# A change to a kernel

A Trainium2 kernel in Tile. Each change is traced through the code before it is run; then its result is given, and at the end why.

## The inputs

From the reference program:

~~~python
D_MODEL = 1024
BATCH = 1
SEQ = 256
DEPTH = 2
HEAD_DIM = 64
A_Q_HEADS = 8
A_KV_HEADS = 2
A_BLOCK = 128
WINDOW = 128
ROPE_THETA = 10000.0
B_HEADS = 8
GRID_W = 64
NA_MAX_KH = 8
NA_KW = 16
NA_QBLOCK_W = 16
NA_SPAN_W = 2 * NA_KW
A_Q_DIM = A_Q_HEADS * HEAD_DIM
A_KV_DIM = A_KV_HEADS * HEAD_DIM
B_DIM = B_HEADS * HEAD_DIM
ATTN_IN = A_Q_DIM + 2 * A_KV_DIM + 3 * B_DIM
ATTN_OUT = A_Q_DIM + B_DIM
SSM_D_INNER = 2 * D_MODEL
SSM_HEAD_DIM = 64
SSM_HEADS = SSM_D_INNER // SSM_HEAD_DIM
SSM_GROUPS = 8
SSM_STATE = 128
SSM_CONV = 5
SSM_CHUNK = 128
SSM_CONV_DIM = SSM_D_INNER + 2 * SSM_GROUPS * SSM_STATE
SSM_IN = SSM_D_INNER + SSM_CONV_DIM + 2 * SSM_HEADS
D_FF = 4 * D_MODEL
DN_ALPHA = (2 * DEPTH) ** 0.25
DN_BETA = (8 * DEPTH) ** -0.25
LN_EPS = 1e-5
RMS_EPS = 1e-5
NEG_INF = -1e30
N_ATTN_LAYERS = (DEPTH + 1) // 2
N_SSM_LAYERS = DEPTH // 2
EPS = 1e-6
BLOCK_Q = 128
RET_HEADS = 4
RET_DK = 64
RET_DV = 128
RET_CHUNK = 128
FOX_HEADS = 4
FOX_DH = 128
MLA_HEADS = 4
def setup_inputs(seed=0):
    out = dict(first_inputs(seed))
    for name, value in second_inputs(seed + 1).items():
        if name != "x":
            out[name + "_2"] = value
    return out
def setup_inputs(seed=0):
    import zlib
    import numpy as np
    out = dict(_drawn_inputs(seed))
    spreads = {}
    factors = {'attn_sink': 8.0,
     'attn_rpb': 5.934,
     'ssm_conv_b': 3.34,
     'ssm_D': 3.925,
     'mla_q_norm_g_2': 8.0,
     'mla_kv_norm_g_2': 5.379,
     'gate_b_2': 8.0,
     'router_grp_b_2': 5.941,
     'router_exp_b_2': 8.0}
    for name, (base, spread) in spreads.items():
        noise = np.random.default_rng([zlib.crc32(name.encode()), seed]).standard_normal(out[name].shape)
        drawn = base * np.exp(spread * noise) if base else spread * noise
        out[name] = __import__('jax').numpy.asarray(drawn.astype(out[name].dtype))
    for name, factor in factors.items():
        out[name] = (out[name] * factor).astype(out[name].dtype)
    return out
~~~

## The kernel

This version passes the check below. Parts that the changes do not touch are left out, as marked.

~~~python
import math
from contextlib import ExitStack, nullcontext
import numpy as np
import concourse.bass as bass
import concourse.tile as tile
from concourse import mybir
F32 = mybir.dt.float32
FR = mybir.dt.float32r
I32 = mybir.dt.int32
AF = mybir.ActivationFunctionType
OP = mybir.AluOpType
PSUM = bass.MemoryType.PSUM
T, D, DEPTH = 256, 1024, 2
AHEAD = 60
ALPHA = (2 * DEPTH) ** 0.25
NEG = -1e30
def f32(a):
    return a.bitcast(F32)
class Job:
    def __init__(self, src, nk, ncol, nsplit):
        self.src, self.nk, self.ncol, self.nsplit = src, nk, ncol, nsplit
        self.raw = None
class Half:
    def __init__(self, job, i):
        self.job, self.i = job, i
        self.hi = self.lo = None
def rows(w, k0, nk, c0, ncol, nsplit=2):
    src = w[k0 * 128:(k0 + nk) * 128, c0:c0 + ncol].rearrange("(k p) n -> p k n", p=128)
    return Job(src, nk, ncol, nsplit)
def cols(w, nk, parts, nsplit=2):
    src = [w[0:nk * 128, c0:c0 + n].rearrange("(k p) n -> p k n", p=128) for c0, n in parts]
    return Job(src, nk, sum(n for _, n in parts), nsplit)
class Stream:
    def __init__(self, K, raw_bufs, split_bufs, lag=0):
        self.K, self.RB, self.RS, self.lag = K, raw_bufs, split_bufs, lag
# ... lines 36 to 42 stand in the diff
            for i in range(j.nsplit):
                self.halves.append(Half(j, i))
    def _dmas(self):
        while self.n_dma < len(self.jobs) and self.live < self.RB:
            j = self.jobs[self.n_dma]
            raw = self.K.ring.tile([128, 2048], F32, name="raw", tag="raw", bufs=self.RB)
            j.raw = raw[:, :j.nk * j.ncol].rearrange("p (k n) -> p k n", k=j.nk)
            if isinstance(j.src, list):
                c = 0
                for a in j.src:
                    n = a.shape[2]
                    self.K.nc.sync.dma_start(j.raw[:, :, c:c + n], a)
                    c += n
            else:
                self.K.nc.sync.dma_start(j.raw, j.src)
            self.live += 1
            self.n_dma += 1
    def _split(self):
        h = self.halves[self.n_split]
        j = h.job
        nc = self.K.nc
        size = j.nk * j.ncol // j.nsplit
        hi = self.K.ring.tile([128, 1024], FR, name="hi", tag="hi", bufs=self.RS)
# ... lines 66 to 72 stand in the diff
            h.hi = hi[:, :size].rearrange("p (k n) -> p k n", k=kk)
            h.lo = lo[:, :size].rearrange("p (k n) -> p k n", k=kk)
        else:
            h.hi, h.lo = hi[:, None, :size], lo[:, None, :size]
        self.n_split += 1
        if h.i == j.nsplit - 1:
            self.live -= 1
    def pump(self, lag=None):
        lag = self.lag if lag is None else lag
        self._dmas()
        while self.n_split < len(self.halves) and self.n_split < self.n_done + self.RS - lag:
            if self.halves[self.n_split].job.raw is None:
                break
            self._split()
            self._dmas()
    def get(self, n):
        while self.n_split < self.n_taken + n:
            self._dmas()
            assert self.n_split < self.n_done + self.RS
            self._split()
        g = self.halves[self.n_taken:self.n_taken + n]
        self.n_taken += n
        self.pump()
        return g
    def done(self, n):
        self.n_done += n
        self.pump()
class Kern:
    def __init__(self, ctx, tc, ins, raw_bufs=4, split_bufs=8):
        self.ctx, self.tc, self.nc, self.I = ctx, tc, tc.nc, ins
        self.ring = ctx.enter_context(tc.tile_pool(name="ring", bufs=1, reuse_waits="tile"))
        self.cst = ctx.enter_context(tc.tile_pool(name="cst", bufs=1, reuse_waits="tile"))
        self.xp = ctx.enter_context(tc.tile_pool(name="xp", bufs=1, reuse_waits="tile"))
        self.rp = ctx.enter_context(tc.tile_pool(name="rows", bufs=1, reuse_waits="tile"))
        self.tp = ctx.enter_context(tc.tile_pool(name="tail", bufs=1, reuse_waits="tile"))
        self.ps = ctx.enter_context(tc.tile_pool(name="ps", bufs=1, space=PSUM))
        self.ready = {}
        self.last = None
        self.ws = Stream(self, raw_bufs, split_bufs)
        self.sides = []
    def side(self, gen, per_tick=1.0):
        self.sides.append([gen, per_tick, 0.0])
    def tick(self):
        for s in list(self.sides):
            s[2] += s[1]
            while s[2] >= 1.0:
                s[2] -= 1.0
                try:
                    next(s[0])
                except StopIteration:
                    self.sides.remove(s)
                    break
    def drain(self):
        while self.sides:
            for s in list(self.sides):
                try:
                    next(s[0])
                except StopIteration:
                    self.sides.remove(s)
    def acc(self):
        return self.ps.tile([128, 512], F32, name="acc", tag="acc", bufs=4)
    def acc2(self):
        return self.pb([128, 512], tag="pb2")
    def pb(self, shape, tag="pb", bufs=2):
        n = int(np.prod(shape[1:]))
        t = self.ps.tile([128, 512], F32, name=tag, tag=tag, bufs=bufs)[:shape[0], :n]
        if len(shape) == 3:
            t = t.rearrange("p (a b) -> p a b", a=shape[1])
        elif len(shape) == 4:
            t = t.rearrange("p (a b c) -> p a b c", a=shape[1], b=shape[2])
        return t
    def mm3(self, P, ah, al, bh, bl, start, stop):
        nc = self.nc
        nc.tensor.matmul(P, ah, bh, start=start, stop=False)
        nc.tensor.matmul(P, ah, bl, start=False, stop=False)
        nc.tensor.matmul(P, al, bh, start=False, stop=stop)
# ... lines 149 to 163 left out
    def dense_a(self, xT, nh, Ps, k0=0, start=True, stop=True, toks=(0, 1), view=None, ticks=True):
        k = k0
        for i in range(nh):
            h, = self.ws.get(1)
            self.a_half(h, xT, k, Ps, toks, start and i == 0, stop and i == nh - 1, view)
            k += h.hi.shape[1]
            self.ws.done(1)
            if ticks:
                self.tick()
    def dense_a_skew(self, xT, nh, Ps, k0, start, after, before=None, hold=False):
        hs = self.ws.get(nh)
        for t in range(2):
            if before is not None:
                before(t)
            for c in range(len(Ps[t])):
                k = k0
                for i, h in enumerate(hs):
# ... lines 181 to 186 left out
        elif r is None:
            self.ws.done(nh)
        else:
            self.last = r
            with self.tc.issue_after(r):
                self.ws.done(nh)
# ... lines 193 to 202 left out
    def b_halves(self, xT, hs, Ps, k):
        for i, h in enumerate(hs):
            self.b_half(h, xT, k, Ps, i == 0, i == len(hs) - 1)
            k += h.hi.shape[1]
    def dense_b(self, xT, nh, Ps, k0=0, ticks=True):
        k = k0
        for i in range(nh):
            h, = self.ws.get(1)
            self.b_half(h, xT, k, Ps, i == 0, i == nh - 1)
            k += h.hi.shape[1]
            self.ws.done(1)
            if ticks:
                self.tick()
    def tsplit(self, src, dst, tok, k0, nk, scale=None):
        nc = self.nc
        dh, dl = dst
        ts = slice(tok * 128, tok * 128 + 128)
        for c in range(0, nk, 4):
# ... lines 221 to 225 left out
            if scale is None:
                nc.scalar.activation(dh[:, o, ts], P, AF.Copy)
                nc.vector.tensor_tensor(dl[:, o, ts], P, f32(dh[:, o, ts]), OP.subtract)
            else:
                nc.scalar.activation(dh[:, o, ts], P, AF.Copy, scale=scale)
                nc.vector.scalar_tensor_tensor(dl[:, o, ts], P, scale, f32(dh[:, o, ts]), op0=OP.mult, op1=OP.subtract)
    def pair(self, pool, nk, name, bufs=None, n=T):
# ... lines 233 to 235 left out
        return self.tc.high_priority(offset=n) if t == 0 else nullcontext()
    def place(self, pool, *tags):
        for name, kb, bufs, dt in tags:
            pool.tile([128, int(kb * 256)], dt, name=name, tag=name, bufs=bufs)
    def load_row(self, pool, src, n, name, tag=None, eng=None):
        t = pool.tile([128, n], F32, name=name, tag=tag or name)
        (eng or self.nc.sync).dma_start(t, bass.AP(tensor=src.tensor, offset=src.offset, ap=[[0, 128], [1, n]]))
        return t
    def row(self, src):
        t = self.rp.tile([128, D], F32, name="row", tag="row", bufs=3)
# ... lines 246 to 255 left out
    def rstd(self, var, eps, name="rstd"):
# ... lines 257 to 260 left out
        self.pow = nc.gpsimd.tensor_tensor(r[:, :n], r[:, :n], self.mhalf[:, :n], OP.pow).ins
        return r
    def layer_norm_tok(self, tok, P, g, b):
        nc = self.nc
        y = self.x[:, tok]
# ... lines 266 to 273 left out
        for c in range(2):
            s = slice(c * 512, c * 512 + 512)
            nc.vector.scalar_tensor_tensor(y[:, s], y[:, s], ag[:, 0:1], g[:, s], op0=OP.subtract, op1=OP.mult)
            i = nc.vector.scalar_tensor_tensor(y[:, s], y[:, s], r[:, 0:1], b[:, s], op0=OP.mult, op1=OP.add)
        return i.ins
# ... lines 279 to 293 left out
    c["slot"] = np.broadcast_to(np.tile(np.arange(1, 65), 2)[None], (128, 128))
# ... lines 295 to 309 left out
def np_dmask():
    lg = np.log1p(-np.exp2(-5.0 - np.arange(4)))
    m, n = np.arange(128)[:, None], np.arange(256)[None, :]
    d = np.where(n >= m, np.exp(lg[:, None, None] * np.maximum(n - m, 0)), 0.0) * 0.125
# ... lines 314 to 339 left out
def rope(K, pool, dst, src, tok, nh, cos, sin, tag="rope"):
# ... lines 341 to 345 left out
    nc.vector.tensor_tensor(dst[:, :, 0:32], a[:, :, 0:32], b[:, :, 32:64], OP.add)
    nc.vector.tensor_tensor(dst[:, :, 32:64], a[:, :, 32:64], b[:, :, 0:32], OP.add)
def softmax_heads(K, pool, heads, scale, o_dst):
    nc = K.nc
    pend = []
    def scores(h):
        qk, bias, sink, v = heads[h]
        S = K.pb([128, 2, 256], tag="pb2", bufs=2)
# ... lines 354 to 371 left out
    def trans(s):
        PT = K.pb([128, 2, 2, 128])
        for kb in range(2):
            for qt in range(2):
                nc.tensor.transpose(PT[:, kb, qt], s[:, qt, kb * 128:kb * 128 + 128], K.ident)
        pT = pool.tile([128, 2, 2, 128], F32, name="smT", tag="smT", bufs=2)
        nc.scalar.activation(pT, PT, AF.Copy)
# ... lines 379 to 399 left out
def attn_layer(K):
    nc, tc, I, ws = K.nc, K.tc, K.I, K.ws
    with ExitStack() as ctx:
# ... lines 403 to 415 left out
        Pq = [[K.acc()], [K.acc()]]
# ... lines 417 to 423 left out
        Ps = [[K.acc()[:, :256]], [K.acc()[:, :256]]]
# ... lines 425 to 433 left out
        def side_a():
# ... lines 435 to 445 left out
            for h in range(8):
                gq, r = divmod(h, 4)
                ps = slice(gq * 64, gq * 64 + 64)
                heads.append(([(qaT[ps, r], kaT[ps])], win.rearrange("p (t k) -> p t k", t=2),
# ... lines 450 to 455 left out
        for dst, sc in ((qbT, 0.125), (kbT, 1.0)):
            P2 = [K.acc().rearrange("p (a b) -> p a b", a=2) for _ in range(2)]
            K.dense_b(xT, 4, [(P2[f // 2][:, f % 2], f * 128, f % 2 == 0) for f in range(4)])
            for f in range(2):
                nc.scalar.activation(dst[:, 2 * f:2 * f + 2], P2[f], AF.Copy, scale=sc)
        Ps = [[K.acc()], [K.acc()]]
# ... lines 462 to 465 left out
        def side_b():
            heads = []
            for h in range(8):
# ... lines 469 to 472 left out
                heads.append(([(qbT[ps, h // 2], kbT[ps, h // 2])], nab[:, h % 2], None, vb[:, :, h * 64:h * 64 + 64]))
# ... lines 474 to 479 left out
        A = [[K.acc(), K.acc()] for t in range(2)]
# ... lines 481 to 486 left out
def mlp_layer(K, l):
    nc, tc, I, ws = K.nc, K.tc, K.I, K.ws
    with ExitStack() as ctx:
# ... lines 490 to 492 left out
        A = [[K.acc(), K.acc()] for t in range(2)]
        hTs = {}
        def hid(f):
            hT = K.tail_pair() if f % 2 else K.pair(p, 4, "hT")
            P2 = [K.pb([128, 2, 256]), K.pb([128, 2, 256], tag="pb2")]
            K.dense_b(xT, 4, [(P2[i // 2][:, i % 2], i * 128, i % 2 == 0) for i in range(4)])
            for c in range(2):
# ... lines 500 to 503 left out
                nc.scalar.activation(hT[0][:, cs], r, AF.Square)
                nc.vector.tensor_tensor(q, r, r, OP.mult)
                nc.vector.tensor_tensor(hT[1][:, cs], q, f32(hT[0][:, cs]), OP.subtract)
            hTs[f] = hT
        hTs[0] = K.pair(p, 4, "hT")
        Ph = [[K.pb([128, 512], tag="pb2")] for _ in range(2)]
# ... lines 510 to 526 left out
        K.ready[0, 0] = [K.row(K.mod[0][1:2]), None]
    K.dense_a_skew(hTs[7], 4, A, 0, False, lambda t: K.layer_norm_tok(t, A[t], g, b))
def ssm_jobs(I):
# ... lines 530 to 532 left out
    for g in range(8):
        j += [rows(w, 0, 8, 2048 + g * 256, 256), cols(w, 8, [(4096 + g * 128, 128), (5120 + g * 128, 128)])]
        if g < 6:
            j.append(z(g + 2))
    return j + [rows(wo, k, 2, 0, 1024) for k in range(0, 16, 2)]
def log1p_exp(K, pool, v, n, name, tag=None):
# ... lines 539 to 554 left out
def ssm_layer(K):
    nc, tc, I, ws = K.nc, K.tc, K.I, K.ws
    with ExitStack() as ctx:
# ... lines 558 to 574 left out
        def z_tiles():
            zss.append(p.tile([128, 2, 256], F32, name="zs", tag="zs", bufs=3))
            return [[K.acc()[:, :256]], [K.acc()[:, :256]]]
        hs = ws.get(4)
        Pz = [z_tiles(), z_tiles()]
        for t in range(2):
            with K.early(t, AHEAD):
                K.tsplit(K.x[:, t], xT, t, 0, 8)
            for i, h in enumerate(hs):
                K.a_half(h, xT, i % 2 * 4, Pz[i // 2], (t,), i % 2 == 0, i % 2 == 1)
                if t == 1:
                    ws.done(1)
# ... lines 587 to 589 left out
        P = K.pb([128, 192])
# ... lines 591 to 596 left out
        P = K.acc()[:, :256]
# ... lines 598 to 600 left out
        P = K.pb([128, 2, 64])
# ... lines 602 to 611 left out
        P = K.pb([128, 3, 2, 32])
# ... lines 613 to 620 left out
        for t in range(2):
            nc.vector.tensor_tensor(wo[:, t], L[:, 2, t], L[:, t, t], OP.subtract)
# ... lines 623 to 629 left out
        nc.vector.tensor_tensor(Ls[:, :, 64:128], Lf, f32(Ls[:, :, 0:64]), OP.subtract)
        P = K.pb([128, 2, 128])
# ... lines 632 to 636 left out
        def conv(dst, P, c, pool_eng):
# ... lines 638 to 644 left out
            acc = p.tile([128, 256], F32, name="ca", tag="ca", bufs=3)
            nc.scalar.activation(acc, P, AF.Identity, scale=w(2), bias=bias)
            for j, d, e in ((0, slice(2, 256), slice(0, 254)), (1, slice(1, 256), slice(0, 255)),
                            (3, slice(0, 255), slice(1, 256)), (4, slice(0, 254), slice(2, 256))):
                if pool_eng:
# ... lines 650 to 652 left out
                    nc.gpsimd.tensor_tensor(acc[:, d], acc[:, d], tmp[:, :n], OP.add)
                else:
                    nc.vector.scalar_tensor_tensor(acc[:, d], u[:, e], w(j), acc[:, d], op0=OP.mult, op1=OP.add)
            th = p.tile([128, 256], F32, name="cth", tag="cth", bufs=2)
            nc.scalar.activation(th, acc, AF.Tanh, scale=0.5)
            nc.vector.scalar_tensor_tensor(dst, th, 1.0, acc, op0=OP.add, op1=OP.mult)
        def core(g, BT, CT, xsT, zs):
# ... lines 660 to 687 left out
            for d in range(2):
                for r in range(0, 4, 2):
                    R = K.pb([128, 2, 256], tag="pb2")
# ... lines 691 to 713 left out
            Y = K.pb([128, 2, 4, 64])
            for t in range(2):
                for h in range(4):
                    for d in range(2):
                        nc.tensor.matmul(Y[:, t, h], E[d][:, h, t], xw[:, d, t, h], start=(d == 0), stop=(d == 1))
            nc.vector.tensor_tensor(y, y, Y, OP.add)
# ... lines 720 to 728 left out
        for g in range(8):
            xsT = p.tile([128, 2, 256], F32, name="xsT", tag="xsT", bufs=2)
            P = K.acc().rearrange("p (a b) -> p a b", a=2)
# ... lines 732 to 736 left out
            P = K.acc().rearrange("p (a b) -> p a b", a=2)
# ... lines 738 to 746 left out
        A = [[K.acc(), K.acc()] for t in range(2)]
# ... lines 748 to 760 left out
def ada(K, p, l):
    nc, I = K.nc, K.I
    last = K.last
    loads, ws = [(j, k) for j in range(6) for k in range(8)], {}
    nxt = [0]
    def load():
        if nxt[0] < len(loads):
            j, k = loads[nxt[0]]
            w = ws[j, k] = p.tile([128, D], F32, name="adaw", tag="adaw", bufs=4)
# ... lines 770 to 773 left out
    for j in range(6):
        acc = p.tile([128, D], F32, name="adac", tag="adac", bufs=2)
        row = p.tile([128, D], F32, name="adar", tag="adar", bufs=1)
# ... lines 777 to 780 left out
        for k in range(8):
            w = ws.pop((j, k))
            with nullcontext() if last is None or j > 1 else K.tc.issue_after(last):
                if k == 0:
                    nc.vector.tensor_scalar(acc, w, K.cact[:, k:k + 1], None, op0=OP.mult)
                else:
                    nc.vector.scalar_tensor_tensor(acc, w, K.cact[:, k:k + 1], acc, op0=OP.mult, op1=OP.add)
            load()
            yield
        for c in range(2):
            P = K.acc2()
            nc.tensor.matmul(P[0:1], K.c["ones"][:, 0:1], acc[:, c * 512:c * 512 + 512], start=True, stop=True)
            nc.vector.tensor_tensor(row[0:1, c * 512:c * 512 + 512], P[0:1], row[0:1, c * 512:c * 512 + 512], OP.add)
        if j in (1, 4):
            nc.vector.scalar_tensor_tensor(row[0:1], row[0:1], 1.0, gain[0:1], op0=OP.add, op1=OP.mult)
        nc.sync.dma_start(K.mod[l][j:j + 1], row[0:1])
        yield
def ada_alone(K):
    with ExitStack() as ctx:
        p = ctx.enter_context(K.tc.tile_pool(name="adap", bufs=1, reuse_waits="tile"))
        for l in range(2):
            for _ in ada(K, p, l):
                pass
def setup2(K, p):
    nc, I = K.nc, K.I
    cr = p.tile([8, 128], F32, name="cr")
    nc.scalar.dma_start(cr, I["c_2"][0].rearrange("(k p) -> k p", p=128))
    pos = p.tile([128, 2], I32, name="pos")
    nc.scalar.dma_start(pos, I["positions_2"][0].rearrange("(t p) -> p t", p=128))
    th = p.tile([8, 128], F32, name="sth")
    nc.scalar.activation(th, cr, AF.Tanh, scale=0.5)
    nc.vector.scalar_tensor_tensor(cr, th, 1.0, cr, op0=OP.add, op1=OP.mult)
    P = K.pb([128, 8])
    nc.tensor.transpose(P, cr, K.ident[0:8, 0:8])
    K.cact = K.cst.tile([128, 8], F32, name="cact")
    nc.scalar.activation(K.cact, P, AF.Copy, scale=0.5)
    pf = p.tile([128, 2], F32, name="pf")
    nc.vector.tensor_copy(pf, pos)
    an = p.tile([128, 2, 32], F32, name="an")
    kk = p.tile([128, 2, 32], F32, name="kk")
    for t in range(2):
        nc.vector.tensor_scalar(an[:, t], K.c["inv"], pf[:, t:t + 1], None, op0=OP.mult)
    big = 12582912.0
    nc.vector.tensor_scalar(kk, an, 1.0 / (2 * math.pi), big, op0=OP.mult, op1=OP.add)
    nc.vector.tensor_scalar(kk, kk, -big, None, op0=OP.add)
    c1 = 6.28125
    c2 = float(np.float32(round((2 * math.pi - c1) * 2 ** 20) / 2 ** 20))
    for cc in (c1, c2, 2 * math.pi - c1 - c2):
        nc.vector.scalar_tensor_tensor(an, kk, -cc, an, op0=OP.mult, op1=OP.add)
    nc.vector.tensor_scalar(an, an, math.pi, -math.pi, op0=OP.min, op1=OP.max)
    nc.vector.scalar_tensor_tensor(kk, an, -1.0, an, op0=OP.mult, op1=OP.max)
    nc.vector.tensor_scalar(kk, kk, -1.0, math.pi / 2, op0=OP.mult, op1=OP.add)
    K.cos2 = K.cst.tile([128, 2, 64], F32, name="cos2")
    K.sin2 = K.cst.tile([128, 2, 64], F32, name="sin2")
    nc.scalar.activation(K.sin2[:, :, 0:32], an, AF.Sin)
    nc.scalar.activation(K.cos2[:, :, 0:32], kk, AF.Sin)
    nc.scalar.activation(K.sin2[:, :, 32:64], K.sin2[:, :, 0:32], AF.Copy, scale=-1.0)
    nc.scalar.activation(K.cos2[:, :, 32:64], K.cos2[:, :, 0:32], AF.Copy)
def mixer_jobs(I, l):
    w, wq, wkv = I["w_in_2"][l], I["mla_wq_up_2"][l], I["mla_wkv_up_2"][l]
    gw, bw, ow = I["gate_w_2"][l], I["branch_w_2"][l], I["out_w_2"][l]
    j = []
    for c, n in ((3072, 452), (1536, 512), (2048, 512), (2560, 512), (0, 512), (512, 512), (1024, 512)):
        j += [rows(w, 0, 4, c, n), rows(w, 4, 4, c, n)]
    j += [rows(wq, 0, 2, 0, 768), rows(wkv, 0, 1, 0, 1024, 1)]
    for i in (1, 0, 2):
        for c in range(2):
            j += [rows(gw, 0, 4, i * D + c * 512, 512), rows(gw, 4, 4, i * D + c * 512, 512),
                  rows(bw[i], 0, 4, c * 512, 512)]
    return j + [rows(ow, k, 2, 0, 1024) for k in range(0, 8, 2)]
def rms_gain(K, tok, dst, sq, g, eps=1e-6):
    nc = K.nc
    ss = K.tp.tile([128, 2], F32, name="rss", tag="rss", bufs=2)
# ... lines 854 to 860 stand in the diff
    for c in range(2):
        s = slice(c * 512, c * 512 + 512)
        if shift is None:
            i = nc.vector.tensor_scalar(dst[:, s], dst[:, s], r[:, 0:1], None, op0=OP.mult)
        else:
            i = nc.vector.scalar_tensor_tensor(dst[:, s], dst[:, s], r[:, 0:1], shift[:, s], op0=OP.mult, op1=OP.add)
    return i.ins
def rms_tok(K, tok, dst, sq, g, shift=None):
    rms_scale(K, dst, rms_gain(K, tok, dst, sq, g), shift)
def causal_heads(K, pool, heads, o_dst):
    nc = K.nc
    def scores(h):
        qk, bias, v = heads[h]
        S = K.pb([128, 384], tag="pb2", bufs=2)
        for i, (qT, kT) in enumerate(qk):
            nc.tensor.matmul(S[:, 0:128], qT[:, 0:128], kT[:, 0:128], start=(i == 0), stop=(i == len(qk) - 1))
        for i, (qT, kT) in enumerate(qk):
            nc.tensor.matmul(S[:, 128:384], qT[:, 128:256], kT, start=(i == 0), stop=(i == len(qk) - 1))
        s = pool.tile([128, 384], F32, name="sm", tag="sm", bufs=2)
        m = pool.tile([128, 8], F32, name="smx", tag="smx", bufs=4)
        parts = (slice(0, 128), slice(128, 384))
        for qt, q in enumerate(parts):
            nc.vector.tensor_tensor_reduce(out=s[:, q], in0=S[:, q], in1=bias[:, q], op0=OP.add, op1=OP.max,
                                           scale=1.0, scalar=-3e38, accum_out=m[:, qt:qt + 1])
        nc.vector.tensor_scalar(m[:, 2:4], m[:, 0:2], -1.0, None, op0=OP.mult)
        for qt, q in enumerate(parts):
            nc.scalar.activation(s[:, q], s[:, q], AF.Exp, bias=m[:, 2 + qt:3 + qt], accum_out=m[:, 4 + qt:5 + qt])
        nc.vector.reciprocal(m[:, 6:8], m[:, 4:6])
        return s, m
    def trans(s):
        PT = K.pb([128, 3, 128])
        for i in range(3):
            nc.tensor.transpose(PT[:, i], s[:, i * 128:i * 128 + 128], K.ident)
        pT = pool.tile([128, 3, 128], F32, name="smT", tag="smT", bufs=1)
        nc.scalar.activation(pT, PT, AF.Copy)
        return pT
    def out(h, pT, m):
        v = heads[h][2]
        O = K.pb([128, 2, 128])
        nc.tensor.matmul(O[:, 0], pT[:, 0], v[:, 0], start=True, stop=True)
        nc.tensor.matmul(O[:, 1], pT[:, 1], v[:, 0], start=True, stop=False)
        nc.tensor.matmul(O[:, 1], pT[:, 2], v[:, 1], start=False, stop=True)
        d = o_dst(h)
        for qt in range(2):
            nc.vector.tensor_scalar(d[:, qt], O[:, qt], m[:, 6 + qt:7 + qt], None, op0=OP.mult)
    n = len(heads)
    st, tr = {}, {}
    for i in range(n + 2):
        if i < n:
            st[i] = scores(i)
        if 0 <= i - 1 < n:
            tr[i - 1] = trans(st[i - 1][0])
        if 0 <= i - 2 < n:
            out(i - 2, tr.pop(i - 2), st.pop(i - 2)[1])
        yield
def retention(K, p, qkT, rv, rg, dm):
    nc = K.nc
    def scores(h):
        ps = slice((h % 2) * 64, (h % 2) * 64 + 64)
        qT, kT = qkT[ps, h // 2], qkT[ps, 2 + h // 2]
        S = K.pb([128, 384], tag="pb2", bufs=2)
# ... lines 922 to 927 left out
    def out(h, s):
# ... lines 929 to 940 left out
        for t in range(2):
            nc.vector.tensor_scalar(ya[:, t], O[:, t], ag[:, t, 0:1], r[:, t:t + 1], op0=OP.subtract, op1=OP.mult)
# ... lines 943 to 950 left out
def mixer_layer(K, l):
    nc, tc, I, ws = K.nc, K.tc, K.I, K.ws
    with ExitStack() as ctx:
        p = ctx.enter_context(tc.tile_pool(name="mix", bufs=1, reuse_waits="tile"))
        gain, shift = K.norm_rows(l, 0)
        if shift is None:
            with tc.high_priority(offset=200):
                shift = p.tile([128, D], F32, name="sh", tag="gt")
                nc.sync.dma_start(shift, bass.AP(tensor=K.mod[l].tensor, offset=K.mod[l].offset, ap=[[0, 128], [1, D]]))
# ... lines 960 to 965 left out
        hT = K.pair(p, 8, "xT")
        def norm(t):
            with K.early(t, AHEAD):
                rms_tok(K, t, hn[:, t], p.tile([128, D], F32, name="rsq", tag="yb"), gain, shift)
                K.tsplit(hn[:, t], hT, t, 0, 8)
        ms = p.tile([128, 2, 452], F32, name="ms", tag="gt")
        Pm = [[K.acc()[:, :452]], [K.acc()[:, :452]]]
        def keep(t):
            nc.scalar.activation(ms[:, t], Pm[t][0], AF.Copy)
        K.dense_a_skew(hT, 4, Pm, 0, True, keep, norm)
# ... lines 976 to 996 left out
        for dst, sc in ((fqT, 128 ** -0.5), (fkT, 1.0)):
            P2 = [K.acc().rearrange("p (a b) -> p a b", a=2) for _ in range(2)]
            K.dense_b(hT, 4, [(P2[f // 2][:, f % 2], f * 128, f % 2 == 0) for f in range(4)])
            for f in range(2):
                nc.scalar.activation(dst[:, 2 * f:2 * f + 2], P2[f], AF.Copy, scale=sc)
        kpeT = p.tile([128, 256], F32, name="kpeT")
        P = K.pb([128, 2, 128])
# ... lines 1004 to 1009 left out
        P = K.pb([128, 2, 4])
# ... lines 1011 to 1014 left out
        nc.scalar.activation(fq, P, AF.Copy, scale=-1.0)
        for h in range(4):
            R = K.pb([128, 256], tag="pb2")
# ... lines 1018 to 1022 left out
        Ps = [[K.acc()], [K.acc()]]
        K.dense_a(hT, 4, Ps)
# ... lines 1025 to 1032 left out
        Ps = [[K.acc()], [K.acc()]]
        K.dense_a(hT, 4, Ps)
        for t in range(2):
# ... lines 1036 to 1040 left out
            PT = K.pb([128, 4, 128])
            for i in range(4):
                nc.tensor.transpose(PT[:, i], rq[:, 2 * i:2 * i + 2].rearrange("p a b -> p (a b)"), K.ident)
            nc.scalar.activation(qkT[:, :, t * 128:t * 128 + 128], PT, AF.Copy)
        for dst in (rv, rg):
            Ps = [[K.acc()], [K.acc()]]
            K.dense_a(hT, 4, Ps)
            for t in range(2):
                P = Ps[t][0]
                if dst is rv:
# ... lines 1051 to 1060 left out
        hs = ws.get(2)
        P2 = [K.acc().rearrange("p (a b) -> p a b", a=2) for _ in range(2)]
        K.b_halves(mv, hs, [(P2[f // 2][:, f % 2], f * 192, f % 2 == 0) for f in range(4)], 0)
        for f in range(2):
            nc.scalar.activation(qnT[:, 2 * f:2 * f + 2], P2[f], AF.Copy, scale=sc)
        for t in range(2):
            P = K.acc().rearrange("p (h d) -> p h d", h=8)[:, 0:4]
            ts = slice(t * 128, t * 128 + 128)
            for k in range(2):
                wh, wl = (x[:, 0].rearrange("p (h d) -> p h d", h=4)[:, :, 128:192] for x in (hs[k].hi, hs[k].lo))
# ... lines 1071 to 1073 left out
            PT = K.pb([128, 2, 128])
            for i in range(2):
                nc.tensor.transpose(PT[:, i], qpe[:, 2 * i:2 * i + 2].rearrange("p a b -> p (a b)"), K.ident)
            nc.scalar.activation(qpeT[:, :, t * 128:t * 128 + 128], PT, AF.Copy, scale=sc)
        ws.done(2)
        hs = ws.get(1)
        P2 = [K.acc().rearrange("p (a b) -> p a b", a=2) for _ in range(2)]
        K.b_halves(mv, hs, [(P2[f // 2][:, f % 2], f * 256, f % 2 == 0) for f in range(4)], 2)
        for f in range(2):
            nc.scalar.activation(knT[:, 2 * f:2 * f + 2], P2[f], AF.Copy)
        for t in range(2):
            P = K.acc()
            ts = slice(t * 128, t * 128 + 128)
            wh, wl = (x[:, 0].rearrange("p (h d) -> p h d", h=4)[:, :, 128:256] for x in (hs[0].hi, hs[0].lo))
            K.mm3(P.rearrange("p (h d) -> p h d", h=4), mv[0][:, 2, ts], mv[1][:, 2, ts], wh, wl, True, True)
            nc.scalar.activation(vc[:, t], P, AF.Copy)
        ws.done(1)
# ... lines 1091 to 1093 left out
        def attn():
            yield from retention(K, p, qkT, rv, rg, dm)
            heads = []
            for h in range(4):
                ps = slice((h % 2) * 64, (h % 2) * 64 + 64)
                heads.append(([(qnT[:, h], knT[:, h]), (qpeT[ps, h // 2], kpeT[ps])], K.c["caus"],
# ... lines 1100 to 1103 left out
        for n, (i, y) in enumerate(((1, yb), (0, rg), (2, yc))):
# ... lines 1105 to 1111 left out
            for c in range(2):
                cs = slice(c * 512, c * 512 + 512)
                Pg = [[K.acc()], [K.acc()]]
                K.dense_a(hT, 4, Pg)
# ... lines 1116 to 1119 left out
                Pb = [[K.acc()], [K.acc()]]
# ... lines 1121 to 1133 left out
        A = [[K.acc(), K.acc()] for t in range(2)]
# ... lines 1135 to 1137 left out
    def after(t):
# ... lines 1139 to 1142 left out
        return i.ins
    K.dense_a_skew(last, 4, A, 0, False, after, hold=True)
# ... lines 1145 to 1154 left out
def route(K, p, lg, ranks):
    nc = K.nc
    X = mybir.AxisListType.X
    small = lambda name, n, dt=F32: p.tile([128, 2, n], dt, name=name)
    g, gm = small("g", 4), p.tile([128, 2], F32, name="gm")
    f = p.tile([128, 2], F32, name="gf")
    nc.vector.tensor_reduce(gm, lg[:, :, 0:4], axis=X, op=OP.max)
    for t in range(2):
        nc.vector.scalar_tensor_tensor(g[:, t], lg[:, t, 0:4], gm[:, t:t + 1], K.c["rank4"], op0=OP.is_equal, op1=OP.mult)
    nc.vector.tensor_reduce(f, g, axis=X, op=OP.max)
    for t in range(2):
        nc.vector.tensor_scalar(g[:, t], K.c["rank4"], f[:, t:t + 1], -1e30, op0=OP.not_equal, op1=OP.mult)
    me = small("me", 32)
    nc.vector.tensor_tensor(me.rearrange("p t (g e) -> p t g e", g=4), lg[:, :, 4:36].rearrange("p t (g e) -> p t g e", g=4),
                            g[:, :, :, None].to_broadcast([128, 2, 4, 8]), OP.add)
    top, key, kt = small("top", 8), small("key", 32), small("kt", 8)
    sel = small("sel", 32, FR)
    for t in range(2):
        nc.vector.max(top[:, t], me[:, t])
    for t in range(2):
        nc.vector.scalar_tensor_tensor(key[:, t], me[:, t], top[:, t, 1:2], K.c["rank32"], op0=OP.is_ge, op1=OP.mult)
    for t in range(2):
        nc.vector.scalar_tensor_tensor(key[:, t], me[:, t], top[:, t, 1:2], key[:, t], op0=OP.is_gt, op1=OP.add)
    for t in range(2):
        nc.vector.max(kt[:, t], key[:, t])
    for t in range(2):
        i = nc.vector.tensor_scalar(sel[:, t], key[:, t], kt[:, t, 1:2], None, op0=OP.is_ge)
    before, ones = ranks[:, 0], ranks[:, 1]
    P = K.pb([128, 3, 32])
    nc.tensor.matmul(P[:, 0], before, sel[:, 0], start=True, stop=True)
    nc.tensor.matmul(P[:, 1], before, sel[:, 1], start=True, stop=False)
    nc.tensor.matmul(P[:, 1], ones, sel[:, 0], start=False, stop=True)
    nc.tensor.matmul(P[:, 2], ones, sel[:, 0], start=True, stop=False)
    nc.tensor.matmul(P[:, 2], ones, sel[:, 1], start=False, stop=True)
    SV = small("SV", 32)
    nc.vector.scalar_tensor_tensor(SV, P[:, 0:2], 1.0, f32(sel), op0=OP.add, op1=OP.mult)
    cnt = p.tile([128, 32], F32, name="cnt")
    nc.scalar.activation(cnt, P[:, 2], AF.Copy)
    return i.ins, SV, f32(sel), cnt, gm, top[:, :, 0], me
def weigh(K, p, lg, sel, cnt, gm, m1, me):
    nc = K.nc
    small = lambda name, n: p.tile([128, 2, n], F32, name=name)
    bc = lambda x, n: x[:, :, None].to_broadcast([128, 2, n])
    X = mybir.AxisListType.X
    eg = small("eg", 4)
    gw = p.tile([128, 2], F32, name="gw")
    nc.vector.tensor_tensor(eg, lg[:, :, 0:4], bc(gm, 4), OP.subtract)
    nc.vector.tensor_tensor(me, me, bc(m1, 32), OP.subtract)
    nc.scalar.activation(eg, eg, AF.Exp)
    nc.scalar.activation(me, me, AF.Exp)
    nc.vector.tensor_reduce(gw, eg, axis=X, op=OP.add)
    nc.vector.reciprocal(gw, gw)
    z = p.tile([128, 2], F32, name="rz")
    nc.vector.tensor_reduce(z, me, axis=X, op=OP.add)
    nc.vector.reciprocal(z, z)
    W = small("W", 32)
    nc.vector.tensor_tensor(W, me, bc(z, 32), OP.mult)
    nc.vector.tensor_tensor(W, W, sel, OP.mult)
    nc.vector.tensor_reduce(z, W, axis=X, op=OP.add)
    nc.vector.reciprocal(z, z)
    nc.vector.tensor_tensor(z, z, gw, OP.mult)
    nc.vector.tensor_tensor(W, W, bc(z, 32), OP.mult)
    mx = p.tile([128, 1], F32, name="cmax")
    nc.vector.tensor_reduce(mx, cnt, axis=X, op=OP.max)
    most = p.tile([128, 1], I32, name="most")
    nc.vector.tensor_copy(most, mx)
    return W, most
def moe_layer(K, l):
    nc, tc, I, ws = K.nc, K.tc, K.I, K.ws
    with ExitStack() as ctx:
        p = ctx.enter_context(tc.tile_pool(name="moe", bufs=1, reuse_waits="tile"))
        out = K.tail(F32)
        rw = p.tile([128, 8, 36], F32, name="rw")
        nc.scalar.dma_start(rw[:, :, 0:4], I["router_grp_w_2"][l].rearrange("(k p) n -> p k n", p=128))
        nc.scalar.dma_start(rw[:, :, 4:36], I["router_exp_w_2"][l].rearrange("(k p) n -> p k n", p=128))
        rb = p.tile([128, 36], F32, name="rb")
        for o, n, nme in ((0, 4, "router_grp_b_2"), (4, 32, "router_exp_b_2")):
            src = I[nme][l]
            nc.scalar.dma_start(rb[:, o:o + n], bass.AP(tensor=src.tensor, offset=src.offset, ap=[[0, 128], [1, n]]))
        ranks = p.tile([128, 2, 128], FR, name="ranks")
        nc.vector.tensor_copy(ranks[:, 0], K.c["stri"])
        nc.vector.tensor_copy(ranks[:, 1], K.c["ones"])
        h2h = p.tile([128, 2, D], FR, name="h2h")
        h2l = p.tile([128, 2, D], FR, name="h2l")
        with tc.tile_pool(name="moef", bufs=1, reuse_waits="tile") as q:
            K.place(q, ("XT", 2, 10, FR), ("OHT", 4, 1, F32), ("OH", 2, 1, FR), ("OHw", 0.5, 2, F32), ("s1", 1, 1, F32),
# ... lines 1241 to 1278 stand in the diff
                XT[G] = (OH, {})
                for t in range(2):
                    i = nc.vector.tensor_tensor(OH[:, t], K.c["slot"][:, None, 0:64].to_broadcast([128, 4, 64]),
                                                SV[:, t, 4 * G:4 * G + 4][:, :, None].to_broadcast([128, 4, 64]), OP.is_equal)
                return i.ins
            def oht(G, a):
                if a == 0:
                    OHT[G] = q.tile([128, 4, 256], F32, name="OHT", tag="OHT", bufs=1)
                PT = K.pb([128, 2, 2, 128])
                for b in range(2):
                    e = 4 * G + a + b
                    for t in range(2):
                        w = q.tile([128, 128], F32, name="OHw", tag="OHw", bufs=2)
                        nc.vector.tensor_scalar(w, K.c["slot"], SV[:, t, e:e + 1], W[:, t, e:e + 1],
                                                op0=OP.is_equal, op1=OP.mult)
                        nc.tensor.transpose(PT[:, b, t], w, K.ident)
                nc.scalar.activation(OHT[G][:, a:a + 2], PT.rearrange("p b t l -> p b (t l)"), AF.Copy)
            def gather(G, d0, d1):
                OH, xt = XT[G]
                for d in range(d0, d1):
                    P = K.pb([128, 2, 4, 64])
                    ds = slice(d * 128, d * 128 + 128)
                    for i, h in enumerate((h2h, h2l)):
                        for t in range(2):
                            nc.tensor.matmul(P[:, i].rearrange("p e s -> p (e s)"), h[:, t, ds],
                                             OH[:, t].rearrange("p e s -> p (e s)"), start=(t == 0), stop=(t == 1))
                    xt[d] = q.tile([128, 4, 128], FR, name="XT", tag="XT", bufs=10)
                    dst = xt[d].rearrange("p e (i s) -> p i e s", i=2)
                    for i in range(2):
                        if d % 2 == 0:
                            nc.scalar.activation(dst[:, i], P[:, i], AF.Copy)
                        else:
                            nc.vector.tensor_copy(dst[:, i], P[:, i])
            def up(e):
                G, i = divmod(e, 4)
                P = K.acc()
                k = 0
                for _ in range(4):
                    h, = ws.get(1)
                    for kk in range(2):
                        for j, w in enumerate((h.hi, h.lo)):
                            nc.tensor.matmul(P, XT[G][1][k][:, i], w[:, kk], start=(k == 0 and j == 0),
                                             stop=(k == 7 and j == 1))
                        k += 1
                    done()
                H[e].append(q.tile([128, 512], F32, name="H", tag="H", bufs=3))
                nc.scalar.activation(H[e][-1], P, AF.Copy)
            def act(e):
                PT = K.pb([128, 2, 4, 64])
                for j in range(2):
                    for f in range(4):
                        nc.tensor.matmul(PT[:, j, f], H[e][j][:, f * 128:f * 128 + 128], K.c["dup"], start=True, stop=True)
                del H[e]
                s = q.tile([128, 4, 64], F32, name="s1", tag="s1", bufs=1)
                AH[e] = q.tile([128, 4, 2, 64], FR, name="ah", tag="ah", bufs=1)
                nc.scalar.activation(s, PT[:, 0], AF.Silu)
                nc.vector.tensor_tensor(s, s, PT[:, 1], OP.mult)
                nc.scalar.activation(AH[e][:, :, 0], s, AF.Copy)
                nc.vector.tensor_tensor(AH[e][:, :, 1], s, f32(AH[e][:, :, 0]), OP.subtract)
            def down(e):
                P = [K.pb([128, 512], tag="pb2") for _ in range(2)]
                for f in range(4):
                    h, = ws.get(1)
# ... lines 1342 to 1345 left out
                    done()
                del AH[e]
                Y[e] = q.tile([128, D], F32, name="Y", tag="Y", bufs=5)
                for c in range(2):
                    nc.scalar.activation(Y[e][:, c * 512:c * 512 + 512], P[c], AF.Copy)
            def scatter(G, t, c):
                cs = slice(c * 512, c * 512 + 512)
                P = K.pb([128, 512])
                for i in range(4):
                    nc.tensor.matmul(P, OHT[G][:, i, t * 128:t * 128 + 128], Y[4 * G + i][:, cs], start=(i == 0), stop=(i == 3))
# ... lines 1356 to 1359 left out
            def last(e):
                for t in range(2):
                    for c in range(2):
                        nc.tensor.matmul(Pl[t][c], OHT[7][:, e - 28, t * 128:t * 128 + 128], Y[e][:, c * 512:c * 512 + 512],
                                         start=(e == 28), stop=(e == 31))
            todo = []
            def done():
                ws.done(1)
                if todo:
                    todo.pop(0)()
            later = lambda f, *a: todo.append(lambda: f(*a))
            prep = gather_prep(0)
            gather(0, 0, 8)
            with tc.issue_after(prep):
                W, most = weigh(K, p, lg, *parts)
# ... lines 1375 to 1378 left out
            for e in range(1, 33):
# ... lines 1380 to 1402 left out
                if e == 32:
                    Pl = [[K.acc() for c in range(2)] for t in range(2)]
# ... lines 1405 to 1415 left out
        general(K, q, l, W, SV, most, h2h, h2l, out)
# ... lines 1417 to 1421 left out
def general(K, p, l, W, SV, most, h2h, h2l, out):
    nc, tc, I = K.nc, K.tc, K.I
    n = nc.values_load(most[0:1, 0:1], min_val=0, max_val=T)
    with tc.If(n > CAP):
        with tc.For_i(0, 32, 1) as e:
# ... lines 1427 to 1434 left out
            nc.vector.tensor_copy(sv, SV[:, :, one].rearrange("p t o -> p (t o)"))
            nc.vector.tensor_copy(wv, W[:, :, one].rearrange("p t o -> p (t o)"))
            for base in (CAP, CAP + 128):
# ... lines 1438 to 1442 left out
                PT = K.pb([128, 2, 128])
                for t in range(2):
                    nc.vector.tensor_scalar(oh[:, t], it, sb[:, t:t + 1], None, op0=OP.is_equal)
                    nc.vector.tensor_scalar(ow[:, t], oh[:, t], wv[:, t:t + 1], None, op0=OP.mult)
                    nc.tensor.transpose(PT[:, t], ow[:, t], K.ident)
                nc.scalar.activation(oT, PT, AF.Copy)
                xt = p.tile([128, 8, 128], F32, name="gxt")
                for d in range(0, 8, 4):
                    P = K.pb([128, 4, 128])
                    for i in range(4):
                        ds = slice((d + i) * 128, (d + i) * 128 + 128)
                        for j, (h, t) in enumerate(((h2h, 0), (h2l, 0), (h2h, 1), (h2l, 1))):
                            nc.tensor.matmul(P[:, i], f32(h[:, t, ds]), oh[:, t], start=(j == 0), stop=(j == 3))
                    nc.vector.tensor_copy(xt[:, d:d + 4], P)
                P1, P3 = K.acc(), K.acc()
# ... lines 1458 to 1464 left out
                PT = K.pb([128, 4, 128])
                for f in range(4):
                    nc.tensor.transpose(PT[:, f], a[:, f * 128:f * 128 + 128], K.ident)
                aT = p.tile([128, 4, 128], F32, name="gaT")
                nc.scalar.activation(aT, PT, AF.Copy)
                y = p.tile([128, 2, 512], F32, name="gy")
                w2 = weight("exp_w2_2", 4, 1024)
                for c in range(2):
                    P = K.acc()
# ... lines 1474 to 1476 left out
                for t in range(2):
                    for c in range(2):
                        P = K.acc()
# ... lines 1480 to 1482 left out
def final_norm(K, dst):
    nc = K.nc
    with ExitStack() as ctx:
# ... lines 1486 to 1488 left out
        for t in range(2):
            rms_tok(K, t, o[:, t], p.tile([128, D], F32, name="rsq", tag="rsq", bufs=2), g)
            nc.sync.dma_start(dst[0, t * 128:t * 128 + 128], o[:, t])
_C, _OFF = np_consts()
ALL = ("attn", "mlp0", "ssm", "mlp1", "mix0", "moe0", "mix1", "moe1", "fin")
def program(ctx, tc, ins, out, phases=ALL, opts=None):
    nc = tc.nc
    K = Kern(ctx, tc, ins, **(opts or {}))
    plan = {"attn": lambda: attn_jobs(ins), "mlp0": lambda: mlp_order(ins, 0), "mlp1": lambda: mlp_order(ins, 1), "ssm": lambda: ssm_jobs(ins),
            "mix0": lambda: mixer_jobs(ins, 0), "mix1": lambda: mixer_jobs(ins, 1), "ada": lambda: [],
            "moe0": lambda: moe_jobs(ins, 0), "moe1": lambda: moe_jobs(ins, 1), "fin": lambda: []}
    for ph in phases:
        K.ws.plan(plan[ph]())
    K.x = K.xp.tile([128, 2, D], F32, name="x", tag="x")
    nc1 = _OFF["win"][0]
    call = K.cst.tile([128, nc1], F32, name="call")
    nc.sync.dma_start(call[:, 0:128], ins["consts"][:, 0:128])
    for t in range(2):
        nc.sync.dma_start(K.x[:, t], ins["x"][0, t * 128:t * 128 + 128])
    K.c = {k: call[:, o:o + n] for k, (o, n) in _OFF.items() if o < nc1}
    K.ident = K.c["ident"]
    o = _OFF["tri"][0]
    K.tri1 = call[:, o:o + 256]
    K.dram = ctx.enter_context(tc.tile_pool(name="dram", bufs=1, space=bass.MemoryType.DRAM))
    K.mod = [K.dram.tile([6, D], F32, name=f"mod{l}") for l in range(2)]
    K.with_ada = True
    K.mhalf = K.cst.tile([128, 16], F32, name="mhalf")
    nc.vector.memset(K.mhalf, -0.5)
    K.ws.pump()
    nc.scalar.dma_start(call[:, 128:nc1], ins["consts"][:, 128:nc1])
# ... lines 1519 to 1534 left out
def kernel(**inputs):
# ... lines 1536 to 1542 left out
    ins = {n: nc.dram_tensor(f"in_{n}", a.shape, mybir.dt.from_np(a.dtype), kind="ExternalInput").ap()
           for n, a in arrays.items()}
    out = nc.dram_tensor("out_0", (1, T, D), F32, kind="ExternalOutput").ap()
    with tile.TileContext(nc, schedule_with_timeline_sim=True) as tc:
        with ExitStack() as ctx:
            program(ctx, tc, ins, out)
    r = run_bass_kernel_spmd(nc, [{f"in_{n}": a for n, a in arrays.items()}], core_ids=[0])
    return r.results[0]["out_0"]
~~~

## The check

Each version is built for the chip and then run in the instruction-level simulator with its race detector on. The run must end, and the outputs must be finite and agree with the reference within bounds. A version can fail by a data race, a semaphore race, a deadlock, NaN or inf, wrong values, a read of memory that it has not written, or a refusal by the build. The simulator fills memory that was never written with NaN and refuses most reads of bytes that still belong to an earlier tile. Tile gives a tile its slot at its first write; tiles of one tag take their slots in the order in which the code first writes them, while other ready work may be reordered; a deadlock over slots is found when the kernel is built. The race detector takes semaphore waits and drains, with what follows from them, as order. Queue order serves between TensorE's matmuls and transposes, except in the row-tile case below; on another engine it does not order a compute instruction's write after an earlier compute instruction's read, whatever the distance. It also counts as data races, when nothing orders them, two engines on one PSUM bank and 32-partition quadrant, reads included; two matmuls from different row tiles of one tiling mode into one bank and quadrant; and two Pool instructions in which different Q7 cores both read or both write the same 16 partitions, the cores being counted from each operand's start partition. A wait on an engine's compute instruction covers its earlier compute instructions. Most reads of SBUF or PSUM bytes last written under another tensor's name are refused, padding included.

## Change 1, to the kernel above

~~~diff
--- before.py
+++ after.py
@@ -36,7 +36,7 @@
         self.jobs, self.halves = [], []
         self.n_dma = self.n_split = self.n_taken = self.n_done = 0
         self.live = 0
-        self.on_pool = False
+        self.pools = ()
     def plan(self, jobs):
         for j in jobs:
             self.jobs.append(j)
@@ -66,7 +66,7 @@
         lo = self.K.ring.tile([128, 1024], FR, name="lo", tag="lo", bufs=self.RS)
         flat = j.raw.rearrange("p k n -> p (k n)")[:, h.i * size:(h.i + 1) * size]
         nc.scalar.activation(hi[:, :size], flat, AF.Copy)
-        eng = nc.gpsimd if self.on_pool else nc.vector
+        eng = nc.gpsimd if self.pools and self.pools[self.n_split % 4] else nc.vector
         eng.tensor_tensor(lo[:, :size], flat, f32(hi[:, :size]), OP.subtract)
         if j.nk % j.nsplit == 0:
             kk = j.nk // j.nsplit
@@ -854,7 +854,7 @@
     K.squared = nc.scalar.activation(sq, K.x[:, tok], AF.Square, scale=D ** -0.5, accum_out=ss[:, 0:1]).ins
     for c in range(2):
         s = slice(c * 512, c * 512 + 512)
-        nc.vector.tensor_tensor(dst[:, s], K.x[:, tok, s], g[:, s], OP.mult)
+        K.gained = nc.vector.tensor_tensor(dst[:, s], K.x[:, tok, s], g[:, s], OP.mult).ins
     return K.rstd(ss[:, 0:1], eps)
 def rms_scale(K, dst, r, shift=None):
     nc = K.nc
@@ -1241,38 +1241,42 @@
                     ("ah", 2, 1, FR))
             gain, shift = K.norm_rows(l, 1)
             lg = p.tile([128, 2, 36], F32, name="lg")
+            copied = None
             def logits(src, hT):
+                nonlocal copied
                 for c in range(0, 8, 4):
                     PT = K.pb([128, 4, 128])
                     for i in range(4):
                         nc.tensor.transpose(PT[:, i], src[:, (c + i) * 128:(c + i + 1) * 128], K.ident)
-                    K.copied = nc.scalar.activation(hT[c // 4], PT, AF.Copy).ins
+                    copied = nc.scalar.activation(hT[c // 4], PT, AF.Copy).ins
                 P = K.pb([128, 36], tag="pb2")
                 for k in range(8):
                     nc.tensor.matmul(P, hT[k // 4][:, k % 4], rw[:, k], start=(k == 0), stop=(k == 7))
                 return P
             hs = [q.tile([128, D], F32, name="hn", tag="Y", bufs=5) for t in range(2)]
-            rs, Pr, scaled = [], [], []
+            rs, Pr = [], []
             for t in range(2):
                 with K.early(t, AHEAD):
                     rs.append(rms_gain(K, t, hs[t], q.tile([128, D], F32, name="rsq", tag="Y", bufs=5), gain))
                     Pr.append(logits(hs[t], [q.tile([128, 4, 128], F32, name="hTf", tag="H", bufs=3) for c in range(2)]))
-                    scaled.append(rms_scale(K, hs[t], rs[t], shift))
-                if t == 0:
-                    sT = q.tile([128, 2, 4, 128], F32, name="sT", tag="Y", bufs=5)
-                    nc.vector.tensor_tensor(rb, logits(shift, [sT[:, c] for c in range(2)]), rb, OP.add)
+            sT = q.tile([128, 2, 4, 128], F32, name="sT", tag="Y", bufs=5)
+            with tc.issue_after(K.squared):
+                nc.vector.tensor_tensor(rb, logits(shift, [sT[:, c] for c in range(2)]), rb, OP.add)
+            with tc.issue_after(K.gained):
+                for t in range(2):
+                    rms_scale(K, hs[t], rs[t], shift)
             for t in range(2):
                 nc.vector.scalar_tensor_tensor(lg[:, t], Pr[t], rs[t][:, 0:1], rb, op0=OP.mult, op1=OP.add)
-            with tc.issue_after(K.pow), tc.issue_after(K.copied):
+            chosen, SV, *parts = route(K, p, lg, ranks)
+            with tc.issue_after(K.pow), tc.issue_after(copied):
                 for t in range(2):
-                    nc.scalar.activation(h2h[:, t], hs[t], AF.Copy)
+                    i = nc.scalar.activation(h2h[:, t], hs[t], AF.Copy)
                 nc.gpsimd.tensor_tensor(h2l[:, 0], hs[0], f32(h2h[:, 0]), OP.subtract)
-                ws.on_pool = True
-                ws.done(4)
-                ws.on_pool = False
-            chosen, SV, *parts = route(K, p, lg, ranks)
-            with tc.issue_after(chosen):
-                nc.vector.tensor_tensor(h2l[:, 1], hs[1], f32(h2h[:, 1]), OP.subtract)
+                with tc.issue_after(i.ins), tc.issue_after(chosen):
+                    nc.vector.tensor_tensor(h2l[:, 1], hs[1], f32(h2h[:, 1]), OP.subtract)
+                    ws.pools = (1, 1, 0, 1)
+                    ws.done(4)
+                    ws.pools = ()
             XT, OHT, H, AH, Y = {}, {}, {}, {}, {}
             def gather_prep(G):
                 OH = q.tile([128, 2, 4, 64], FR, name="OH", tag="OH", bufs=1)
~~~

### Trace

1. The diff, hunk by hunk.
- `Stream.__init__`: `on_pool` becomes `pools = ()`.
- `_split`: the engine for the `lo` subtract is now chosen by `self.pools[self.n_split % 4]`. It touches ring tags `hi`, `lo` and `raw`.
- `rms_gain`: stores the last gain multiply as `K.gained`. No memory changes.
- `moe_layer`: `K.copied` becomes a local `copied` with `nonlocal`. The shift `logits` call moves from inside the `t == 0` trip to after both trips. `rms_scale` moves out of the loop. `route` moves ahead of the `h2h` copies. The second `h2l` subtract and `ws.done(4)` sit under new `issue_after` blocks. It touches SBUF tags `Y` and `H`, PSUM tags `pb` and `pb2`, and tiles `rb`, `lg`, `h2h` and `h2l`.

2. `pools`. Is the tuple indexed in range, and is the operand legal on both engines? `self.n_split % 4` is 0 to 3, and `(1, 1, 0, 1)` has four entries. With `()` the `and` yields the empty tuple, which is false, so VectorE is taken. `flat`, `hi` and `lo` are ring tiles in SBUF, so GpSimd may take them, which the Trainium skill (PSUM) forbids only for PSUM operands. `n_split` is incremented after the choice, so every fourth half goes to VectorE. This closes.

3. `K.gained`. `.ins` is taken from a `tensor_tensor` result, as `self.pow` does. It is assigned in both trips of `c` and for both `t`, so `with tc.issue_after(K.gained)` names the last multiply for t=1. The VectorE instructions in that block are the `rms_scale` ones, which come later in the code. No backward edge arises there.

4. `copied`. `copied = None` stands in `moe_layer`'s scope, and `nonlocal copied` in `logits` binds it. By the time `tc.issue_after(copied)` runs, three `logits` calls have set it, so it is the last copy of the shift call. The name resolves.

5. Tag `Y`, 5 buffers. First writes in code order: t=0 writes `rsq` (the Square) and then `hs[0]`; t=1 writes its `rsq` and then `hs[1]`; then `sT`. That is five tiles in five slots, the same number as before in another order. Nothing waits for a slot among these.

6. Tag `H`, 3 buffers. `logits` for t=0 writes two `hTf` tiles, and t=1 writes two more. The fourth needs the slot of the first, which is released by the t=0 matmuls with k=0..3. Those matmuls need only `hTf` of t=0, `rw` and a `pb2` slot for `Pr[0]`. The shift call uses `sT`, not tag `H`. This closes.

7. Tag `pb`, 2 buffers. Each `PT` is released by its own copy into `hT`, so the six `PT` tiles rotate through two slots. None is held by a later step.

8. Tag `pb2`, 2 buffers. `P = K.pb([128, 36], tag="pb2")` uses the default `bufs=2`, and `pb` makes a whole `[128, 512]` F32 tile, one 2 KiB bank. The PSUM total is `acc` 4, `pb` 2 and `pb2` 2, which is all eight banks, so there is no third slot. How many of these outputs are alive at once?

9. Old order by hand. `logits(hs[0], …)` takes slot 0, kept as `Pr[0]`. `logits(shift, …)` in the t=0 trip takes slot 1, and the `rb` add reads it and is its only reader, so slot 1 is released. `logits(hs[1], …)` takes slot 1 as `Pr[1]`. The two `lg` instructions then read `Pr[0]` and `Pr[1]`. At most two were live.

10. New order by hand. Trip t=0: the eight matmuls write `Pr[0]` in slot 0. Trip t=1: the eight matmuls write `Pr[1]` in slot 1. Neither has been read. Next, `nc.vector.tensor_tensor(rb, logits(shift, [sT[:, c] for c in range(2)]), rb, OP.add)` makes a third `pb2` tile, whose first write is the matmul k=0 on `sT`. It needs slot 0 or slot 1.

11. What releases those slots? The only reader of `Pr[t]` is `nc.vector.scalar_tensor_tensor(lg[:, t], Pr[t], rs[t][:, 0:1], rb, op0=OP.mult, op1=OP.add)`. A release depends on all accessors, so slot 0 needs `lg[:, 0]` and slot 1 needs `lg[:, 1]`. Both read `rb`.

12. Does `lg` have to wait for the shift add? The add writes `rb` before the `lg` lines in code order, so each `lg` has a read-after-write dependency on it. The add reads the third `pb2` tile, so it depends on all eight shift matmuls, and those depend on a slot. The cycle is: shift matmul → release of `Pr[0]` or `Pr[1]` → `lg[:, t]` → `rb` add → shift matmul.

13. Can reordering escape it? Tiles of one tag are first written in the order in which the code writes them: `Pr[0]`, `Pr[1]`, shift. `K.early` and `high_priority` change priorities only and cannot place the shift tile ahead of `Pr[1]`. Even if other ready work moves, all three tiles must be live before either `lg` can run. Other `pb2` users, such as `ada` through `acc2`, can only take slots and add none.

14. Could `shift` be handled otherwise? `norm_rows` is left out, but `shift` goes unconditionally into the transposes of `logits`, so the third tile exists whatever the row holds.

15. Remaining places, briefly. `route` now precedes the `h2h` copies, yet takes `lg` and `ranks` only, so it reads nothing that moved after it. `rms_scale` rewrites `hs` in place after the transposes that read it, and Tile tracks that as write after read. The second `h2l` subtract, under `issue_after(i.ins)` and `issue_after(chosen)`, depends on an earlier ScalarE copy and an earlier VectorE instruction, with no backward edge. The split `lo` writes carry Tile's own semaphores.

16. Weighing. One fault was found, and it is certain on every schedule: three simultaneously live `pb2` tiles in two PSUM slots, with the release of either slot depending on the third. It is met while the schedule of `moe0` is being formed, before anything runs. The forecast is a deadlock over slots found at build.

Verdict before the run: it deadlocks (chance of passing: 2 in 100).

### Result

The version deadlocked.

~~~text
DeadlockException: Deadlock detected!
Tile raw_10389 (needed by I-10390, InstDMACopy from kernel.py::57) is waiting for a slot of tag 'raw' (without tag= or offset=, a tile's tag is its name) of pool 'ring' (bufs=4); all of that tag's slots are held by raw_10010, raw_10050, raw_10130, raw_10164.
Tile pb2_10326 (needed by I-10327, InstMatmult from kernel.py::1254) is waiting for a slot of tag 'pb2' (without tag= or offset=, a tile's tag is its name) of pool 'ps' (bufs=2); all of that tag's slots are held by pb2_10273, pb2_10304.
Tile row_16968 (needed by I-16969, InstDMACopy from kernel.py::246) is waiting for a slot of tag 'row' (without tag= or offset=, a tile's tag is its name) of pool 'rows' (bufs=3); all of that tag's slots are held by row_10490, row_15459, row_15461.
Tile hi_10497 (needed by I-10499, InstActivation from kernel.py::68) is waiting for a slot of tag 'hi' (without tag= or offset=, a tile's tag is its name) of pool 'ring' (bufs=8); all of that tag's slots are held by hi_10110, hi_10126, hi_10144, hi_10160, hi_10381, hi_10385, hi_10391, hi_10395.
If the tiles on a line above must be live at the same time, raise bufs= for their tag or give some of them another tag.
  line 1550, in kernel: with tile.TileContext(nc, schedule_with_timeline_sim=True) as tc:
~~~

## Trying a fix

Step 12 found this cycle: `pb2_10326`, needed by matmul I-10327, is the shift output, and `pb2_10273` and `pb2_10304` are `Pr[0]` and `Pr[1]` in the two slots. The repair moves the shift output to tag `pb`, whose `PT` tiles free themselves by copies.

~~~diff
--- before.py
+++ after.py
@@ -1243,5 +1243,5 @@
             lg = p.tile([128, 2, 36], F32, name="lg")
             copied = None
-            def logits(src, hT):
+            def logits(src, hT, tag="pb2"):
                 nonlocal copied
                 for c in range(0, 8, 4):
@@ -1250,5 +1250,5 @@
                         nc.tensor.transpose(PT[:, i], src[:, (c + i) * 128:(c + i + 1) * 128], K.ident)
                     copied = nc.scalar.activation(hT[c // 4], PT, AF.Copy).ins
-                P = K.pb([128, 36], tag="pb2")
+                P = K.pb([128, 36], tag=tag)
                 for k in range(8):
                     nc.tensor.matmul(P, hT[k // 4][:, k % 4], rw[:, k], start=(k == 0), stop=(k == 7))
@@ -1262,5 +1262,5 @@
             sT = q.tile([128, 2, 4, 128], F32, name="sT", tag="Y", bufs=5)
             with tc.issue_after(K.squared):
-                nc.vector.tensor_tensor(rb, logits(shift, [sT[:, c] for c in range(2)]), rb, OP.add)
+                nc.vector.tensor_tensor(rb, logits(shift, [sT[:, c] for c in range(2)], "pb"), rb, OP.add)
             with tc.issue_after(K.gained):
                 for t in range(2):
~~~

Only `Pr[0]` and `Pr[1]` then stay live in `pb2`. The shift output takes a `pb` slot once a `PT` is copied out, and the `rb` add frees it without needing `lg`; the `pb` tile of `route` comes later. PSUM stays at eight banks. The `raw`, `hi` and `row` waits look downstream, as a VectorE split waits for `chosen`. The remaining risk is a fault of the new order that the deadlock hid. Chance of passing: 85 in 100.

The patched version passed the check.

The pass confirms that one output moved to `pb` breaks the cycle; the patched version was not run on a chip. All orders of change 1 stay. The patch cures the fault and gives up only a little room: the shift output holds one of the two `pb` slots until the `rb` add. Copying each `Pr[t]` to SBUF before the shift matmuls would be another place. The run did not test each hunk of change 1 alone.

## Why change 1 failed

The rule, that tiles live together must not outnumber their tag's slots, comes from the code and the message. Before the change the shift call sat inside `if t == 0`. Its output was read by the `rb` add and released, and that add waited for no `lg` instruction, so `Pr[1]` could take the slot and at most two were live.

On a chip. The build stops while the instructions are being ordered, so no program exists and nothing reaches a chip.

The trace in hindsight. Steps 8 to 13 decided it, and they hold.

Step 14 notes that `norm_rows` is left out, and its finding does not depend on it. Step 15's view of the new `issue_after` edges is supported by the patched version, which keeps them and passes.

To carry over. When a call that allocates from a rotating tag is moved past others whose results are still unread, count the tiles of that tag live at once against its `bufs`, and check whether the readers that would free a slot depend on the moved call.
